# A change to a kernel

A Trainium2 kernel in Tile for eight cores. Each change is traced through the code before it is run; then its result is given, and at the end why.

## The inputs

From the reference program:

~~~python
D_MODEL = 4096
BATCH = 1
SEQ = 256
DEPTH = 1
CHUNK = 64
GMLP_BLOCK = 128
GMLP_WIDTH = D_MODEL // 2
GMLP_GROUP_DIM = 128
GMLP_GROUPS = GMLP_WIDTH // GMLP_GROUP_DIM
DN_WIDTH = D_MODEL // 2
DN_HEAD_DIM = 128
DN_HEADS = DN_WIDTH // DN_HEAD_DIM
CONV_WIDTH = 4
NORM_EPS = 1e-6
IN_SIZES = (GMLP_WIDTH, GMLP_WIDTH, GMLP_WIDTH, 3 * DN_WIDTH, DN_WIDTH, DN_HEADS, DN_HEADS, D_MODEL, D_MODEL)
N_IN_COLS = 3 * GMLP_WIDTH + 4 * DN_WIDTH + 2 * DN_HEADS + 2 * D_MODEL
kernel_name = "hybrid_gmlp_gated_deltanet_trunk"
_first_inputs = setup_float32
_narrow_inputs = setup_float32
~~~

The reference program's inputs, by name, type and shape, before any split over the cores:

~~~text
x: bfloat16 [1, 256, 4096]
norm_g: bfloat16 [1, 4096]
w_in: bfloat16 [1, 4096, 22560]
conv_w: bfloat16 [1, 4, 6144]
a_log: bfloat16 [1, 16]
dt_bias: bfloat16 [1, 16]
dn_norm_g: bfloat16 [1, 128]
ln_g: bfloat16 [1, 2048]
ln_b: bfloat16 [1, 2048]
w_s: bfloat16 [1, 16, 128, 128]
b_s: bfloat16 [1, 16, 128]
w_br_gmlp: bfloat16 [1, 2048, 4096]
w_br_dn: bfloat16 [1, 2048, 4096]
w_out: bfloat16 [1, 4096, 4096]
final_g: bfloat16 [4096]
~~~

## The kernel

This version passes the check below.

~~~python
import concourse.bass as bass
import concourse.tile as tile
from concourse import mybir
from contextlib import ExitStack
BF = mybir.dt.bfloat16
F32 = mybir.dt.float32
AF = mybir.ActivationFunctionType
OP = mybir.AluOpType
AX = mybir.AxisListType
ALL8 = ("core_a", "core_b", "hbm")
EPS = 1e-6
RG = [list(range(8))]
def input_shard_spec():
    return {
        "x": (None, None, ALL8),
        "norm_g": (None, ALL8),
        "w_s": (None, ALL8, None, None),
        "b_s": (None, ALL8, None),
        "ln_g": (None, ALL8),
        "ln_b": (None, ALL8),
        "a_log": (None, ALL8),
        "dt_bias": (None, ALL8),
        "w_br_gmlp": (None, None, ALL8),
        "w_br_dn": (None, None, ALL8),
        "w_out": (None, None, ALL8),
        "final_g": (ALL8,),
    }
def kernel(tc, ins, outs):
    nc = tc.nc
    out = outs[0]
    V, S, G, T = nc.vector, nc.scalar, nc.gpsimd, nc.tensor
    x = ins["x"][0]
    w_in = ins["w_in"][0]
    pid_v = nc.vector.partition_id()
    with ExitStack() as es:
        cst = es.enter_context(tc.sbuf_pool(name="cst", bufs=1))
        wp = es.enter_context(tc.sbuf_pool(name="wp", bufs=9))
        sb = es.enter_context(tc.sbuf_pool(name="sb", bufs=1))
        tmp_es = ExitStack()
        tmp = tmp_es.enter_context(tc.sbuf_pool(name="tmp", bufs=1))
        xp_es = ExitStack()
        xp = xp_es.enter_context(tc.sbuf_pool(name="xp", bufs=1))
        def rsqrt(out, ap, add):
            G.tensor_scalar(out=out, in0=ap, scalar1=add, scalar2=None, op0=OP.add)
            G.tensor_tensor(out=out, in0=out, in1=mhalf[:, 0:ap.shape[1]], op=OP.pow)
        def ag(dst, src):
            with tc.collective(replica_groups=RG, shared_outs=[dst], sems=1) as cc:
                inc = cc.remote_dma_broadcast_einops(dst, src, remote_sem=cc.sems[0], repeat="R p f -> S p R f")
                cc.wait_inc(cc.sems[0], inc, acquire=[dst])
        xs = sb.tile([128, 2, 512], BF, name="xs")
        xv = x.rearrange("(t p) d -> p t d", p=128)
        hT = [sb.tile([128, 8, 256], BF, name="hT%d" % j) for j in range(4)]
        mine = [xp.tile([128, 256], BF, name="mine%d" % j) for j in range(4)]
        part = xp.tile([128, 66], F32, name="part")
        part_all = xp.tile([128, 8, 66], F32, name="part_all")
        win = w_in.rearrange("(k p) c -> p k c", p=128)
        def hk(k):
            return hT[k % 4][:, k // 4, :]
        wA = []
        def load_wA(i):
            w = wp.tile([128, 4, 3, 256], BF, name="w", tag="w")
            k0 = 16 * (i % 2) + i // 2
            for n in range(4):
                if i == 1 and n == 0:
                    V.tensor_copy(w[0:1, n, 0, 0:1], mine[0][0:1, 0:1])
                nc.sync.dma_start(
                    out=w[:, n, :, :],
                    in_=win[:, k0 + 4 * n, 6144:12288].rearrange("p (s c) -> p s c", s=3)[:, :, bass.ds(pid * 256, 256)])
            wA.append(w)
        gk = cst.tile([128, 4], BF, name="gk")
        nc.sync.dma_start(out=gk[:], in_=ins["norm_g"].rearrange("o (k p) -> p (o k)", p=128))
        pid = nc.sync.partition_id()
        S.dma_start(out=xs[:, :, 0:128], in_=xv[:, :, 0:128])
        S.dma_start(out=xs[:, :, 128:512], in_=xv[:, :, 128:512])
        wba = cst.tile([128, 4, 32], BF, name="wba")
        pid_s = nc.scalar.partition_id()
        S.dma_start(out=wba[:], in_=win[:, bass.ds(pid_s * 4, 4), 14336:14368])
        cwt = cst.tile([24, 128], BF, name="cwt")
        alb = cst.tile([128, 2], BF, name="alb")
        dtb = cst.tile([128, 2], BF, name="dtb")
        def load_small():
            cw = ins["conv_w"][0]
            for s in range(3):
                for b in range(2):
                    nc.sync.dma_start(out=cwt[(s * 2 + b) * 4:(s * 2 + b) * 4 + 4, :],
                                      in_=cw[:, bass.ds(pid * 256 + (s * 2048 + b * 128), 128)])
            nc.sync.dma_start(out=alb[:], in_=ins["a_log"][0:1, :].broadcast_to([128, 2]))
            nc.sync.dma_start(out=dtb[:], in_=ins["dt_bias"][0:1, :].broadcast_to([128, 2]))
        def p_in(c0, nk, width, i, dyn):
            return lambda: win[:, i * nk:(i + 1) * nk, bass.ds(pid * dyn + c0, width)]
        def p_loc(src, i):
            v = src.rearrange("(k p) c -> p k c", p=128)
            return lambda: v[:, i * 8:(i + 1) * 8, :]
        PIECES = []
        for c0 in (12288, 4096, 2048, 0):
            PIECES += [((16, 256), p_in(c0, 16, 256, i, 256)) for i in range(2)]
        for c0 in (14368, 18464):
            PIECES += [((8, 512), p_in(c0, 8, 512, i, 512)) for i in range(4)]
        for src, n in ((ins["w_br_gmlp"][0], 2), (ins["w_br_dn"][0], 2), (ins["w_out"][0], 4)):
            PIECES += [((8, 512), p_loc(src, i)) for i in range(n)]
        loaded = []
        def load_to(n):
            while len(loaded) < min(n, len(PIECES)):
                (nk, width), src = PIECES[len(loaded)]
                w = wp.tile([128, nk, width], BF, name="w", tag="w")
                h = nk // 2 if not loaded else nk
                for k in range(0, nk, h):
                    nc.sync.dma_start(out=w[:, k:k + h, :], in_=src()[:, k:k + h, :])
                loaded.append(w)
        def wpiece(i, ahead=7):
            load_to(i + 1 + ahead)
            return loaded[i]
        man_es = ExitStack()
        man_es.enter_context(tc.manual_schedule(engines={mybir.EngineType.PE, mybir.EngineType.DVE}))
        man_io = ExitStack()
        man_io.enter_context(tc.manual_schedule(engines={mybir.EngineType.Pool, mybir.EngineType.SP}))
        warm = cst.tile([128, 256], BF, name="warm")
        V.memset(warm[:], 0.0)
        idb = cst.tile([128, 128], BF, name="idb")
        G.memset(idb[:], 0.0)
        G.affine_select(out=idb[:], in_=idb[:], compare_op=OP.not_equal, fill=1.0, base=0,
                        pattern=[[-1, 128]], channel_multiplier=1)
        mhalf = cst.tile([128, 8], F32, name="mhalf")
        G.memset(mhalf[:], -0.5)
        onesf = cst.tile([128, 128], F32, name="onesf")
        G.memset(onesf[:], 1.0)
        idf = cst.tile([128, 128], F32, name="idf")
        G.tensor_copy(idf[:], idb[:])
        gT = cst.tile([128, 4], F32, name="gT")
        cwT = cst.tile([128, 24], F32, name="cwT")
        rstd = cst.tile([128, 2], F32, name="rstd")
        rstdh = cst.tile([128, 2], F32, name="rstdh")
        RB = cst.tile([128, 256], F32, name="RB")
        cp = tmp.tile([128, 3, 2, 260], BF, name="cp")
        G.memset(cp[:, :, :, 0:4], 0.0)
        onesb = cst.tile([128, 128], BF, name="onesb")
        G.memset(onesb[:], 1.0)
        upf = cst.tile([128, 128], BF, name="upf")
        G.affine_select(out=upf[:], in_=onesb[:], compare_op=OP.is_ge, fill=0.0, base=0,
                        pattern=[[1, 128]], channel_multiplier=-1)
        slf = cst.tile([128, 128], BF, name="slf")
        G.affine_select(out=slf[:], in_=onesb[:], compare_op=OP.is_gt, fill=0.0, base=0,
                        pattern=[[-1, 128]], channel_multiplier=1)
        msk = cst.tile([128, 2, 128], F32, name="msk")
        G.affine_select(out=msk[:, 0, :], in_=onesf[:], compare_op=OP.is_gt, fill=0.0, base=0,
                        pattern=[[1, 128]], channel_multiplier=-1)
        lvl = cst.tile([128, 7, 128], BF, name="lvl")
        blk = cst.tile([128, 8, 128], BF, name="blk")
        def blocks(l):
            s = 1 << l
            nb = 128 // s
            v = blk[:, l, :].rearrange("p (b s) -> p b s", s=s)
            G.affine_select(out=v, in_=onesb[:].rearrange("p (b s) -> p b s", s=s), compare_op=OP.is_ge, fill=0.0,
                            base=0, pattern=[[-s, nb], [0, s]], channel_multiplier=1)
            G.affine_select(out=v, in_=v, compare_op=OP.is_ge, fill=0.0, base=s - 1,
                            pattern=[[s, nb], [0, s]], channel_multiplier=-1)
        psM = es.enter_context(tc.psum_pool(name="psM", bufs=4, reuse_waits="tile"))
        psD = es.enter_context(tc.psum_pool(name="psD", bufs=3, reuse_waits="tile"))
        psT = es.enter_context(tc.psum_pool(name="psT", bufs=1, reuse_waits="tile"))
        def dtile(shape, dt=F32):
            return psD.tile(shape, dt, name="dn", tag="dn")
        def mtile(shape, dt=F32):
            return psM.tile(shape, dt, name="mm", tag="mm")
        acc = {n: mtile([128, 2, 256]) for n in ("q", "k", "vd")}
        wm = psT.tile([128, 256], F32, name="pt", tag="pt")
        def warm_up(n):
            for i in range(n):
                T.matmul(wm[:], lhsT=warm[:, 0:128], rhs=warm[:], start=True, stop=True)
        def xpose(j):
            tp = dtile([128, 256], BF)
            for t in range(2):
                T.transpose(tp[:, t * 128:(t + 1) * 128], xs[:, t, j * 128:(j + 1) * 128], idb[:])
            V.tensor_scalar(out=mine[j][:], in0=tp[:], scalar1=gT[:, j:j + 1], scalar2=None, op0=OP.mult)
        def mmA(i0, i1):
            for i in range(i0, i1):
                for m, n in enumerate(("q", "k", "vd")):
                    for b in range(2):
                        T.matmul(acc[n][:, b, :], lhsT=wA[i // 4][:, i % 4, m, b * 128:(b + 1) * 128],
                                 rhs=hT[i // 8][:, i % 8, :], start=False, stop=i == 31,
                                 skip_group_check=True)
        def mmH(t):
            for i in range(4):
                for m, n in enumerate(("q", "k", "vd")):
                    for b in range(2):
                        T.matmul(acc[n][:, b, t * 128:(t + 1) * 128], lhsT=wA[0][:, i, m, b * 128:(b + 1) * 128],
                                 rhs=hT[0][:, i, t * 128:(t + 1) * 128], start=i == 0 and b == 0 and t == 0, stop=False,
                                 skip_group_check=True)
        def ba_part():
            accb = dtile([128, 2, 32])
            for j in range(4):
                for t in range(2):
                    T.matmul(accb[:, t, :], lhsT=mine[j][:, t * 128:(t + 1) * 128], rhs=wba[:, j, :],
                             start=j == 0 and t == 0, stop=j == 3, skip_group_check=True)
            V.tensor_copy(part[:, 2:66], accb[:].rearrange("p t c -> p (t c)"))
        def masks():
            V.tensor_copy(msk[:, 1, :], upf[:])
            V.tensor_copy(blk[:, 0, :], idf[:])
            V.tensor_copy(blk[:, 7, :], onesb[:])
            for l in range(7):
                V.tensor_tensor(out=lvl[:, l, :], in0=blk[:, l + 1, :], in1=blk[:, l, :], op=OP.subtract)
                V.tensor_tensor(out=lvl[:, l, :], in0=lvl[:, l, :], in1=msk[:, 0, :], op=OP.mult)
        def row_scales():
            V.tensor_reduce(out=rstd[:], in_=part_all[:, :, 0:2].rearrange("p r t -> p t r"), op=OP.add, axis=AX.X)
            rsqrt(rstd[:], rstd[:], EPS)
            rh = tmp.tile([128, 2], BF, name="rh")
            rp = tmp.tile([128, 2, 2], F32, name="rp")
            V.tensor_copy(rh[:], rstd[:])
            V.tensor_copy(rp[:, 0, :], rh[:])
            V.tensor_tensor(out=rp[:, 1, :], in0=rstd[:], in1=rp[:, 0, :], op=OP.subtract)
            dgr = tmp.tile([128, 2, 2, 128], BF, name="dgr")
            for m in range(2):
                for t in range(2):
                    V.tensor_scalar(out=dgr[:, m, t, :], in0=idb[:], scalar1=rp[:, m, t:t + 1], scalar2=None, op0=OP.mult)
            V.tensor_scalar(out=rstdh[:], in0=rstd[:], scalar1=0.5, scalar2=None, op0=OP.mult)
            return dgr
        beta = tmp.tile([128, 2, 2], F32, name="beta")
        gp = tmp.tile([128, 2, 4], BF, name="gp")
        gU = tmp.tile([128, 2, 4, 128], BF, name="gU")
        def decay_terms():
            ba = tmp.tile([128, 2, 2, 2], F32, name="ba")
            for t in range(2):
                for q in range(2):
                    V.tensor_reduce(out=ba[:, t, q, :],
                                    in_=part_all[:, :, bass.ds(pid_v * 2 + (2 + t * 32 + q * 16), 2)].rearrange("p r h -> p h r"),
                                    op=OP.add, axis=AX.X)
            ya = tmp.tile([128, 2, 2], F32, name="ya")
            yb = tmp.tile([128, 2, 2], F32, name="yb")
            gl = tmp.tile([128, 2, 2], F32, name="gl")
            ea = tmp.tile([128, 2], F32, name="ea")
            S.activation(out=ea[:], in_=alb[:], func=AF.Exp)
            for t in range(2):
                V.scalar_tensor_tensor(out=ya[:, t, :], in0=ba[:, t, 1, :], scalar=rstd[:, t:t + 1], in1=dtb[:],
                                       op0=OP.mult, op1=OP.add)
            V.scalar_tensor_tensor(out=yb[:], in0=ya[:], scalar=-1.0, in1=ya[:], op0=OP.mult, op1=OP.min)
            S.activation(out=yb[:], in_=yb[:], func=AF.Exp)
            S.activation(out=yb[:], in_=yb[:], func=AF.Ln, bias=1.0)
            for t in range(2):
                V.tensor_scalar(out=beta[:, t, :], in0=ba[:, t, 0, :], scalar1=rstd[:, t:t + 1], scalar2=None, op0=OP.mult)
            V.scalar_tensor_tensor(out=gl[:], in0=ya[:], scalar=0.0, in1=yb[:], op0=OP.max, op1=OP.add)
            for t in range(2):
                V.scalar_tensor_tensor(out=gl[:, t, :], in0=gl[:, t, :], scalar=-1.0, in1=ea[:], op0=OP.mult, op1=OP.mult)
            glf = gl[:].rearrange("p t h -> p (t h)")
            V.tensor_copy(gp[:, 0, :], glf)
            V.tensor_tensor(out=gp[:, 1, :], in0=glf, in1=gp[:, 0, :], op=OP.subtract)
            gpf = tmp.tile([128, 2, 4], F32, name="gpf")
            V.tensor_copy(gpf[:], gp[:])
            for m in range(2):
                for c in range(4):
                    V.tensor_scalar(out=gU[:, m, c, :], in0=upf[:], scalar1=gpf[:, m, c:c + 1], scalar2=None, op0=OP.mult)
        with tc.collective(replica_groups=RG, shared_outs=[h[:] for h in hT] + [part_all[:]], sems=6) as cc:
            def cast(n, dst, src):
                return cc.remote_dma_broadcast_einops(dst, src, remote_sem=cc.sems[n], repeat="R p f -> S p R f")
            def await_cast(n, inc, dst):
                cc.wait_inc(cc.sems[n], inc, acquire=[dst])
            warm_up(14)
            V.tensor_copy(gT[:], gk[:])
            xpose(0)
            incs = [cast(5 * t, hT[0][:, :, t * 128:(t + 1) * 128], mine[0][:, t * 128:(t + 1) * 128]) for t in range(2)]
            wm = psT.tile([128, 256], F32, name="pt", tag="pt")
            warm_up(6)
            for i in range(8):
                load_wA(i)
                if i == 4:
                    load_small()
            load_to(1)
            for t in range(2):
                await_cast(5 * t, incs[t], hT[0][:, :, t * 128:(t + 1) * 128])
            sqj = xp.tile([128, 512], BF, name="sqj")
            for t in range(2):
                S.activation(out=sqj[:], in_=xs[:, t, :], func=AF.Square, scale=1.0 / 64, accum_out=part[:, t:t + 1])
            mmH(0)
            xpose(1)
            mmH(1)
            inc = cast(1, hT[1][:], mine[1][:])
            blocks(1)
            blocks(2)
            await_cast(1, inc, hT[1][:])
            mmA(4, 8)
            xpose(2)
            inc = cast(2, hT[2][:], mine[2][:])
            for l in range(3, 7):
                blocks(l)
            await_cast(2, inc, hT[2][:])
            mmA(8, 16)
            xpose(3)
            inc3 = cast(3, hT[3][:], mine[3][:])
            mmA(16, 17)
            ba_part()
            inc4 = cast(4, part_all[:], part[:])
            await_cast(3, inc3, hT[3][:])
            await_cast(4, inc4, part_all[:])
            masks()
            mmA(17, 24)
            load_to(2)
            ws = cst.tile([128, 2, 128], BF, name="ws")
            nc.sync.dma_start(out=ws[:], in_=ins["w_s"][0].rearrange("g p q -> p g q"))
            bs = cst.tile([128, 2, 128], BF, name="bs")
            nc.sync.dma_start(out=bs[:], in_=ins["b_s"][0:1, :, :].broadcast_to([128, 2, 128]))
            lng = cst.tile([128, 256], BF, name="lng")
            lnb = cst.tile([128, 256], BF, name="lnb")
            nc.sync.dma_start(out=lng[:], in_=ins["ln_g"].partition_broadcast(128) if hasattr(ins["ln_g"], "partition_broadcast") else ins["ln_g"][0:1, :].broadcast_to([128, 256]))
            nc.sync.dma_start(out=lnb[:], in_=ins["ln_b"][0:1, :].broadcast_to([128, 256]))
            fg = cst.tile([128, 512], BF, name="fg")
            nc.sync.dma_start(out=fg[:], in_=ins["final_g"].rearrange("(o c) -> o c", o=1).broadcast_to([128, 512]))
            dng = cst.tile([128, 1], BF, name="dng")
            nc.sync.dma_start(out=dng[:], in_=ins["dn_norm_g"].rearrange("o e -> e o"))
            cw_ps = psT.tile([128, 24], BF, name="pt", tag="pt")
            T.transpose(cw_ps[:], cwt[:], idb[0:24, 0:24])
            V.tensor_copy(cwT[:], cw_ps[:])
            mmA(24, 30)
            dgr = row_scales()
            rb_ps = psT.tile([128, 2, 128], F32, name="pt", tag="pt")
            for m in range(2):
                T.matmul(rb_ps[:], lhsT=onesb[:], rhs=dgr[:, m, :, :], start=m == 0, stop=m == 1)
            S.copy(RB[:], rb_ps[:])
            decay_terms()
            mmA(30, 32)
        rbb = RB[:].unsqueeze(1).broadcast_to([128, 2, 256])
        man_io.close()
        xp_es.close()
        tmp2 = tmp_es.enter_context(tc.sbuf_pool(name="tmp2", bufs=1, reuse_waits="tile"))
        yd_all = sb.tile([128, 8, 512], BF, name="yd_all")
        szd = sb.tile([128, 2, 256], BF, name="szd")
        shared = {}
        def delta_net():
            cv = tmp2.tile([128, 3, 2, 256], F32, name="cv")
            sT = tmp2.tile([128, 3, 2, 256], BF, name="sT")
            def conv(i, n):
                V.tensor_tensor(out=cp[:, i, :, 4:260], in0=acc[n][:], in1=rbb, op=OP.mult)
                for b in range(2):
                    c0 = (i * 2 + b) * 4
                    V.tensor_scalar(out=cv[:, i, b, :], in0=cp[:, i, b, 4:260], scalar1=cwT[:, c0 + 3:c0 + 4], scalar2=None, op0=OP.mult)
                    for j in range(3):
                        V.scalar_tensor_tensor(out=cv[:, i, b, :], in0=cp[:, i, b, 1 + j:257 + j],
                                               scalar=cwT[:, c0 + j:c0 + j + 1], in1=cv[:, i, b, :], op0=OP.mult, op1=OP.add)
                S.activation(out=sT[:, i, :, :], in_=cv[:, i, :, :], func=AF.Silu)
            conv(1, "k")
            dt_ps = dtile([128, 4, 128])
            yield 2.9
            T.matmul(dt_ps[:], lhsT=slf[:], rhs=gU[:, 0, :, :], start=True, stop=False)
            T.matmul(dt_ps[:], lhsT=slf[:], rhs=gU[:, 1, :, :], start=False, stop=True)
            EM = tmp2.tile([128, 4, 2, 128], F32, name="EM")
            ex = tmp2.tile([128, 4, 128], F32, name="ex")
            S.activation(out=ex[:], in_=dt_ps[:], func=AF.Exp)
            for m in range(2):
                G.tensor_tensor(out=EM[:, :, m, :], in0=ex[:], in1=msk[:, m:m + 1, :].broadcast_to([128, 4, 128]), op=OP.mult)
            gc_ps = dtile([128, 2, 4])
            for i, tri in enumerate((upf, slf)):
                for m in range(2):
                    T.matmul(gc_ps[:, i, :], lhsT=tri[:], rhs=gp[:, m, :], start=i == 0 and m == 0, stop=m == 1,
                             skip_group_check=True)
            gam = tmp2.tile([128, 2, 4], F32, name="gam")
            S.activation(out=gam[:], in_=gc_ps[:], func=AF.Exp)
            S.activation(out=beta[:], in_=beta[:], func=AF.Tanh, scale=0.5)
            V.tensor_scalar(out=beta[:], in0=beta[:], scalar1=0.5, scalar2=0.5, op0=OP.mult, op1=OP.add)
            betaf = beta[:].rearrange("p t h -> p (t h)")
            tok = tmp2.tile([128, 3, 4, 128], BF, name="tok")
            def to_tok(i):
                tps = psT.tile([128, 4, 128], BF, name="pt", tag="pt")
                for t in range(2):
                    for h in range(2):
                        T.transpose(tps[:, t * 2 + h, :], sT[:, i, h, t * 128:(t + 1) * 128], idb[:])
                S.copy(tok[:, i, :, :], tps[:])
            conv(0, "q")
            yield 4.2
            to_tok(1)
            conv(2, "vd")
            yield 4.4
            to_tok(0)
            sq = tmp2.tile([128, 8, 128], F32, name="sq")
            tokf = tok[:].rearrange("p i c d -> p (i c) d")
            V.tensor_tensor(out=sq[:], in0=tokf[:, 0:8, :], in1=tokf[:, 0:8, :], op=OP.mult)
            rn = tmp2.tile([128, 8], F32, name="rn")
            V.tensor_reduce(out=rn[:], in_=sq[:], op=OP.add, axis=AX.X)
            rsqrt(rn[:], rn[:], EPS)
            rq, rk = rn[:, 0:4], rn[:, 4:8]
            V.tensor_scalar(out=rq, in0=rq, scalar1=128.0 ** -0.5, scalar2=None, op0=OP.mult)
            sc = tmp2.tile([128, 4, 4], F32, name="sc")
            V.tensor_tensor(out=sc[:, 0, :], in0=rk, in1=betaf, op=OP.mult)
            V.tensor_tensor(out=sc[:, 1, :], in0=rq, in1=gam[:, 0, :], op=OP.mult)
            V.tensor_tensor(out=sc[:, 2, :], in0=sc[:, 0, :], in1=gam[:, 0, :], op=OP.mult)
            V.tensor_tensor(out=sc[:, 3, :], in0=rk, in1=gam[:, 1, :], op=OP.mult)
            dg = tmp2.tile([128, 4, 4, 128], BF, name="dg")
            bv = tmp2.tile([128, 4, 128], BF, name="bv")
            kd = tmp2.tile([128, 2, 128], BF, name="kd")
            bgk = tmp2.tile([128, 2, 128], BF, name="bgk")
            kq = tmp2.tile([128, 4, 4, 128], BF, name="kq")
            LA = tmp2.tile([128, 4, 2, 128], BF, name="LA")
            for c in range(4):
                V.tensor_scalar(out=dg[:, c, 0, :], in0=idb[:], scalar1=rk[:, c:c + 1], scalar2=None, op0=OP.mult)
                V.tensor_scalar(out=dg[:, c, 1, :], in0=idb[:], scalar1=sc[:, 0, c:c + 1], scalar2=None, op0=OP.mult)
                V.tensor_scalar(out=dg[:, c, 2, :], in0=idb[:], scalar1=rq[:, c:c + 1], scalar2=None, op0=OP.mult)
                if c >= 2:
                    V.tensor_scalar(out=dg[:, c, 3, :], in0=idb[:], scalar1=sc[:, 1, c:c + 1], scalar2=None, op0=OP.mult)
            yield 4.4
            to_tok(2)
            yield 4.2
            for c in range(4):
                n = 4 if c >= 2 else 3
                yield 0.3
                kps = dtile([128, 4, 128])
                T.matmul(kps[:, 0:2, :], lhsT=tok[:, 1, c, :], rhs=dg[:, c, 0:2, :], start=True, stop=True)
                T.matmul(kps[:, 2:n, :], lhsT=tok[:, 0, c, :], rhs=dg[:, c, 2:n, :], start=True, stop=True, skip_group_check=True)
                S.copy(kq[:, c, 0:n, :], kps[:, 0:n, :])
                yield 1.3
                lps = dtile([128, 2, 128])
                T.matmul(lps[:], lhsT=kq[:, c, 0, :], rhs=kq[:, c, 1:3, :], start=True, stop=True)
                V.tensor_tensor(out=LA[:, c, :, :], in0=lps[:], in1=EM[:, c, :, :], op=OP.mult)
                V.tensor_scalar(out=bv[:, c, :], in0=tok[:, 2, c, :], scalar1=betaf[:, c:c + 1], scalar2=None, op0=OP.mult)
                if c < 2:
                    V.tensor_scalar(out=kd[:, c, :], in0=tok[:, 1, c, :], scalar1=sc[:, 3, c:c + 1], scalar2=None, op0=OP.mult)
                else:
                    V.tensor_scalar(out=bgk[:, c - 2, :], in0=tok[:, 1, c, :], scalar1=sc[:, 2, c:c + 1], scalar2=None, op0=OP.mult)
            BL = tmp2.tile([128, 6, 4, 128], BF, name="BL")
            TT = tmp2.tile([128, 2, 4, 128], BF, name="TT")
            TN = tmp2.tile([128, 2, 4, 128], BF, name="TN")
            XX = tmp2.tile([128, 4, 128], BF, name="XX")
            def lm(l):
                return lvl[:, l:l + 1, :].broadcast_to([128, 4, 128])
            V.tensor_tensor(out=XX[:], in0=LA[:, :, 0, :], in1=lm(0), op=OP.mult)
            V.tensor_tensor(out=TT[:, 0, :, :], in0=idb[:].unsqueeze(1).broadcast_to([128, 4, 128]), in1=XX[:], op=OP.subtract)
            for l in range(1, 7):
                V.tensor_tensor(out=BL[:, l - 1, :, :], in0=LA[:, :, 0, :], in1=lm(l), op=OP.mult)
            yield 3.0
            tps = psT.tile([128, 4, 128], BF, name="pt", tag="pt")
            for c in range(4):
                T.transpose(tps[:, c, :], TT[:, 0, c, :], idb[:])
            V.tensor_copy(TN[:, 0, :, :], tps[:])
            cur = 0
            for l in range(1, 7):
                yield 1.6
                xps = dtile([128, 4, 128])
                for c in range(4):
                    T.matmul(xps[:, c, :], lhsT=BL[:, l - 1, c, :], rhs=TN[:, cur, c, :], start=c == 0, stop=True, skip_group_check=True)
                XX = tmp2.tile([128, 4, 128], BF, name="XX")
                S.copy(XX[:], xps[:])
                yield 0.9
                if l < 6:
                    p1 = dtile([128, 4, 128])
                    for c in range(4):
                        T.matmul(p1[:, c, :], lhsT=TT[:, cur, c, :], rhs=XX[:, c, :], start=c == 0, stop=True, skip_group_check=True)
                    V.tensor_tensor(out=TN[:, 1 - cur, :, :], in0=TN[:, cur, :, :], in1=p1[:], op=OP.subtract)
                p2 = dtile([128, 4, 128])
                for c in range(4):
                    T.matmul(p2[:, c, :], lhsT=XX[:, c, :], rhs=TT[:, cur, c, :], start=c == 0, stop=True, skip_group_check=True)
                V.tensor_tensor(out=TT[:, 1 - cur, :, :], in0=TT[:, cur, :, :], in1=p2[:], op=OP.subtract)
                cur = 1 - cur
            TTf = TT[:, cur, :, :]
            yield 1.2
            kc_ps = dtile([128, 2, 128])
            u0_ps = dtile([128, 2, 128])
            for h in range(2):
                T.matmul(u0_ps[:, h, :], lhsT=TTf[:, h, :], rhs=bv[:, h, :], start=h == 0, stop=True, skip_group_check=True)
            W0 = tmp2.tile([128, 2, 128], BF, name="W0")
            S.copy(W0[:], u0_ps[:])
            for h in range(2):
                T.matmul(kc_ps[:, h, :], lhsT=bgk[:, h, :], rhs=TTf[:, 2 + h, :], start=h == 0, stop=True, skip_group_check=True)
            KC = tmp2.tile([128, 2, 128], BF, name="KC")
            V.tensor_scalar(out=KC[:], in0=kc_ps[:], scalar1=-1.0, scalar2=None, op0=OP.mult)
            yield 0.9
            s_ps = dtile([128, 2, 128])
            for h in range(2):
                T.matmul(s_ps[:, h, :], lhsT=kd[:, h, :], rhs=W0[:, h, :], start=h == 0, stop=True, skip_group_check=True)
            S1 = tmp2.tile([128, 2, 128], BF, name="S1")
            S.copy(S1[:], s_ps[:])
            yield 0.8
            w1_ps = dtile([128, 2, 128])
            for h in range(2):
                T.matmul(w1_ps[:, h, :], lhsT=TTf[:, 2 + h, :], rhs=bv[:, 2 + h, :], start=h == 0, stop=False, skip_group_check=True)
            for h in range(2):
                T.matmul(w1_ps[:, h, :], lhsT=KC[:, h, :], rhs=S1[:, h, :], start=False, stop=True, skip_group_check=True)
            W1 = tmp2.tile([128, 2, 128], BF, name="W1")
            S.copy(W1[:], w1_ps[:])
            yield 0.8
            o_ps = dtile([128, 4, 128])
            for h in range(2):
                T.matmul(o_ps[:, h, :], lhsT=LA[:, h, 1, :], rhs=W0[:, h, :], start=h == 0, stop=True, skip_group_check=True)
            for h in range(2):
                T.matmul(o_ps[:, 2 + h, :], lhsT=kq[:, 2 + h, 3, :], rhs=S1[:, h, :], start=False, stop=False, skip_group_check=True)
                T.matmul(o_ps[:, 2 + h, :], lhsT=LA[:, 2 + h, 1, :], rhs=W1[:, h, :], start=False, stop=True, skip_group_check=True)
            osb = tmp2.tile([128, 4, 128], F32, name="osb")
            S.copy(osb[:], o_ps[:])
            osq = tmp2.tile([128, 4, 128], F32, name="osq")
            V.tensor_tensor(out=osq[:], in0=osb[:], in1=osb[:], op=OP.mult)
            ro = tmp2.tile([128, 4], F32, name="ro")
            V.tensor_reduce(out=ro[:], in_=osq[:], op=OP.add, axis=AX.X)
            V.tensor_scalar(out=ro[:], in0=ro[:], scalar1=1.0 / 128, scalar2=None, op0=OP.mult)
            rsqrt(ro[:], ro[:], EPS)
            on = tmp2.tile([128, 4, 128], BF, name="on")
            for c in range(4):
                V.tensor_scalar(out=on[:, c, :], in0=osb[:, c, :], scalar1=ro[:, c:c + 1], scalar2=None, op0=OP.mult)
            yield 6.0
            ops_ = psT.tile([128, 2, 256], BF, name="pt", tag="pt")
            for t in range(2):
                for h in range(2):
                    T.transpose(ops_[:, h, t * 128:(t + 1) * 128], on[:, t * 2 + h, :], idb[:])
            ydT = sb.tile([128, 2, 256], BF, name="ydT")
            V.tensor_tensor(out=ydT[:], in0=ops_[:], in1=szd[:], op=OP.mult)
            ag(yd_all[:], ydT[:].rearrange("p a b -> p (a b)"))
        vg = sb.tile([128, 2, 256], BF, name="vg")
        bnst = sb.tile([128, 2, 6], F32, name="bnst")
        stat = sb.tile([128, 2, 2], F32, name="stat")
        st_all = sb.tile([128, 8, 4], F32, name="st_all")
        vl = sb.tile([128, 2, 256], BF, name="vl")
        gu = sb.tile([128, 2, 256], BF, name="gu")
        uz = sb.tile([128, 2, 256], BF, name="uz")
        ygT = sb.tile([128, 2, 256], BF, name="ygT")
        yg_all = sb.tile([128, 8, 512], BF, name="yg_all")
        gates = [sb.tile([128, 2, 512], BF, name="gt%d" % i) for i in range(2)]
        def seg_w(p0):
            ps = mtile([128, 2, 256])
            shared["ps"] = ps
            for i in range(2):
                w = wpiece(p0 + i)
                for k in range(16):
                    r = i * 16 + k
                    for b in range(2):
                        T.matmul(ps[:, b, :], lhsT=w[:, k, b * 128:(b + 1) * 128], rhs=hk(r),
                                 start=r == 0 and b == 0, stop=r == 31, skip_group_check=True)
                        yield 0.1313
        def filler():
            yield from seg_w(0)
            zs = sb.tile([128, 2, 256], F32, name="zs")
            V.tensor_tensor(out=zs[:], in0=shared["ps"][:], in1=rbb, op=OP.mult)
            S.activation(out=szd[:], in_=zs[:], func=AF.Silu)
            G.tensor_scalar(out=szd[:], in0=szd[:], scalar1=dng[:], scalar2=None, op0=OP.mult)
            tpw = psT.tile([128, 2, 128], BF, name="pt", tag="pt")
            for g in range(2):
                T.transpose(tpw[:, g, :], ws[:, g, :], idb[:])
            S.copy(wsT[:], tpw[:])
            G.memset(wsT[64:128, :, 0:64], 0.0)
            yield from seg_w(2)
            zg = sb.tile([128, 2, 256], F32, name="zs")
            V.tensor_tensor(out=zg[:], in0=shared["ps"][:], in1=rbb, op=OP.mult)
            S.activation(out=uz[:], in_=zg[:], func=AF.Silu)
            v_ps = mtile([128, 2, 256])
            for i in range(2):
                w = wpiece(4 + i)
                for k in range(16):
                    r = i * 16 + k
                    for t in range(2):
                        T.matmul(v_ps[:, t, :], lhsT=hk(r)[:, t * 128:(t + 1) * 128], rhs=w[:, k, :],
                                 start=r == 0 and t == 0, stop=r == 31, skip_group_check=True)
                        yield 0.1313
            for t in range(2):
                S.activation(out=vg[:, t, :], in_=v_ps[:, t, :], func=AF.Gelu, scale=rstd[:, t:t + 1])
                V.bn_stats(out=bnst[:, t, :], in_=vg[:, t, :])
                V.bn_aggr(out=stat[:, t, :], in_=bnst[:, t, :])
            n = 0
            for c in seg_w(6):
                n += 1
                yield c
                if n == 16:
                    ag(st_all[:], stat[:].rearrange("p a b -> p (a b)"))
            us = sb.tile([128, 2, 256], F32, name="zs")
            V.tensor_tensor(out=us[:], in0=shared["ps"][:], in1=rbb, op=OP.mult)
            S.activation(out=gu[:], in_=us[:], func=AF.Gelu)
            V.tensor_tensor(out=uz[:], in0=uz[:], in1=gu[:], op=OP.mult)
            n = 0
            for gi in range(2):
                gps = [mtile([128, 512]) for _ in range(2)]
                for i in range(4):
                    w = wpiece(8 + gi * 4 + i)
                    for k in range(8):
                        r = i * 8 + k
                        for t in range(2):
                            T.matmul(gps[t][:], lhsT=hk(r)[:, t * 128:(t + 1) * 128], rhs=w[:, k, :],
                                     start=r == 0, stop=r == 31)
                            n += 1
                            yield 0.2626
                            if n == 40:
                                norm_v()
                            if n == 84:
                                mix()
                for t in range(2):
                    S.activation(out=gates[gi][:, t, :], in_=gps[t][:], func=AF.Tanh, scale=rstdh[:, t:t + 1])
        wsT = sb.tile([128, 2, 128], BF, name="wsT")
        def norm_v():
            sr = sb.tile([128, 2, 2, 8], F32, name="sr")
            G.tensor_copy(sr[:], st_all[:].rearrange("p r (t s) -> p t s r", t=2))
            mu = sb.tile([128, 2], F32, name="mu")
            rl = sb.tile([128, 2], F32, name="rl")
            dm = sb.tile([128, 2, 8], F32, name="dm")
            def mean(out, v):
                for n in (4, 2):
                    G.tensor_tensor(out=v[:, :, 0:n], in0=v[:, :, 0:n], in1=v[:, :, n:2 * n], op=OP.add)
                G.tensor_tensor(out=out.unsqueeze(2), in0=v[:, :, 0:1], in1=v[:, :, 1:2], op=OP.add)
                G.tensor_scalar(out=out, in0=out, scalar1=0.125, scalar2=None, op0=OP.mult)
            G.tensor_copy(dm[:], sr[:, :, 0, :])
            mean(mu[:], dm[:])
            for t in range(2):
                G.tensor_scalar(out=dm[:, t, :], in0=sr[:, t, 0, :], scalar1=mu[:, t:t + 1], scalar2=None, op0=OP.subtract)
            G.tensor_tensor(out=dm[:], in0=dm[:], in1=dm[:], op=OP.mult)
            G.tensor_tensor(out=dm[:], in0=dm[:], in1=sr[:, :, 1, :], op=OP.add)
            mean(rl[:], dm[:])
            rsqrt(rl[:], rl[:], EPS)
            for t in range(2):
                G.tensor_scalar(out=vl[:, t, :], in0=vg[:, t, :], scalar1=mu[:, t:t + 1], scalar2=rl[:, t:t + 1],
                                op0=OP.subtract, op1=OP.mult)
                G.tensor_tensor(out=vl[:, t, :], in0=vl[:, t, :], in1=lng[:], op=OP.mult)
                G.tensor_tensor(out=vl[:, t, :], in0=vl[:, t, :], in1=lnb[:], op=OP.add)
        def mix():
            mx_ps = psT.tile([128, 2, 256], F32, name="pt", tag="pt")
            for g in range(2):
                for t in range(2):
                    T.matmul(mx_ps[:, g, t * 128:(t + 1) * 128], lhsT=vl[:, t, g * 128:(g + 1) * 128], rhs=wsT[:, g, :],
                             start=g == 0 and t == 0, stop=True, skip_group_check=True)
            mxb = sb.tile([128, 2, 2, 128], F32, name="mxb")
            V.tensor_tensor(out=mxb[:], in0=mx_ps[:].rearrange("p g (t q) -> p g t q", t=2),
                            in1=bs[:].unsqueeze(2).broadcast_to([128, 2, 2, 128]), op=OP.add)
            V.tensor_tensor(out=ygT[:], in0=mxb[:].rearrange("p g t q -> p g (t q)"), in1=uz[:], op=OP.mult)
            ag(yg_all[:], ygT[:].rearrange("p a b -> p (a b)"))
        fl = filler()
        def fill_for(us):
            while us > 0:
                c = next(fl, None)
                if c is None:
                    return
                us -= c
        for us_ in delta_net():
            fill_for(us_)
        fill_for(1e9)
        tmp_es.close()
        late = es.enter_context(tc.sbuf_pool(name="late", bufs=1, reuse_waits="tile"))
        man_es.close()
        man_es.enter_context(tc.manual_schedule(engines={mybir.EngineType.PE, mybir.EngineType.DVE,
                                                         mybir.EngineType.Activation, mybir.EngineType.Pool}))
        load_to(len(PIECES))
        wbr = [loaded[16:18], loaded[18:20]]
        wo = loaded[20:24]
        m_all = [late.tile([128, 8, 512], BF, name="m_all%d" % t) for t in range(2)]
        mg = late.tile([128, 2, 512], F32, name="mg")
        md = late.tile([128, 2, 512], F32, name="md")
        mb = late.tile([128, 2, 512], BF, name="mb")
        def branch(t, bi, lo=0, hi=16, yps=None):
            ya_, dst = ((yg_all, mg), (yd_all, md))[bi]
            if yps is None:
                yps = mtile([128, 512])
            for kk in range(lo, hi):
                T.matmul(yps[:], lhsT=ya_[:, kk // 2, (kk % 2) * 256 + t * 128:(kk % 2) * 256 + t * 128 + 128],
                         rhs=wbr[bi][kk // 8][:, kk % 8, :], start=kk == 0, stop=kk == 15)
            if hi == 16:
                V.scalar_tensor_tensor(out=dst[:, t, :], in0=gates[bi][:, t, :], scalar=1.0, in1=yps[:],
                                       op0=OP.add, op1=OP.mult)
                if bi == 1:
                    V.tensor_tensor(out=mb[:, t, :], in0=mg[:, t, :], in1=md[:, t, :], op=OP.add)
            return yps
        mT = [late.tile([128, 512], BF, name="mT%d" % t) for t in range(2)]
        def merge_t(t):
            mps = psT.tile([128, 4, 128], BF, name="pt", tag="pt")
            for b in range(4):
                T.transpose(mps[:, b, :], mb[:, t, b * 128:(b + 1) * 128], idb[:])
            V.tensor_copy(mT[t][:], mps[:].rearrange("p a b -> p (a b)"))
        def merge_ag(t):
            ag(m_all[t][:], mT[t][:])
        def proj(ps, t, k0, k1, c0, c1):
            for kk in range(k0, k1):
                T.matmul(ps, lhsT=m_all[t][:, kk // 4, (kk % 4) * 128:(kk % 4) * 128 + 128],
                         rhs=wo[kk // 8][:, kk % 8, c0:c1], start=kk == 0, stop=kk == 31)
        epst = late.tile([128, 1], F32, name="epst")
        V.memset(epst[:], EPS)
        rf = [late.tile([128, 1], F32, name="rf%d" % t) for t in range(2)]
        ov = [out[0, t * 128:(t + 1) * 128, :].rearrange("p (r c) -> p r c", r=8) for t in range(2)]
        cuts = ((0, 0, 384), (0, 384, 512), (1, 0, 256), (1, 256, 384), (1, 384, 512))
        rcv = [late.tile([128, 8, (c1 - c0) // 2 + 1], F32, name="rcv%d%d" % (t, c0)) for t, c0, c1 in cuts]
        def send(cc, ps, i):
            t, c0, c1 = cuts[i]
            n = c1 - c0
            yf = late.tile([128, n], F32, name="yf%d" % i)
            V.scalar_tensor_tensor(out=yf[:], in0=ps, scalar=0.5, in1=xs[:, t, c0:c1], op0=OP.mult, op1=OP.add)
            snd = late.tile([128, n // 2 + 1], F32, name="snd%d" % i)
            ysq = late.tile([128, n], BF, name="ysq%d" % i)
            S.activation(out=ysq[:], in_=yf[:], func=AF.Square, scale=1.0 / 64, accum_out=snd[:, n // 2:n // 2 + 1])
            V.tensor_tensor(out=snd[:, 0:n // 2].bitcast(BF), in0=yf[:], in1=fg[:, c0:c1], op=OP.mult)
            return cc.remote_dma_broadcast_einops(rcv[i][:], snd[:], remote_sem=cc.sems[i], repeat="R p f -> S p R f")
        def row_sum(i):
            ss = late.tile([128, 1], F32, name="ss%d" % i)
            n = rcv[i].shape[2]
            V.tensor_reduce(out=ss[:], in_=rcv[i][:, :, n - 1:n], op=OP.add, axis=AX.XY)
            return ss
        def scale_of(t, sums):
            acc = sums[0]
            for ss in sums[1:]:
                V.tensor_tensor(out=acc[:], in0=acc[:], in1=ss[:], op=OP.add)
            S.activation(out=rf[t][:], in_=acc[:], func=AF.Sqrt, bias=epst[:])
            V.reciprocal(rf[t][:], rf[t][:])
        fo = [late.tile([128, 8, 512], BF, name="fo%d" % t) for t in range(2)]
        def store(t, r0, r1, eng, act=()):
            rs_ = slice(r0, r1)
            for i in (4, 3, 2) if t else (1, 0):
                _, c0, c1 = cuts[i]
                src = rcv[i][:, rs_, 0:(c1 - c0) // 2].bitcast(BF)
                if i in act:
                    S.activation(out=fo[t][:, rs_, c0:c1], in_=src, func=AF.Copy, scale=rf[t][:])
                else:
                    V.tensor_scalar(out=fo[t][:, rs_, c0:c1], in0=src, scalar1=rf[t][:], scalar2=None, op0=OP.mult)
            eng.dma_start(out=ov[t][:, rs_, :], in_=fo[t][:, rs_, :])
        branch(0, 0)
        branch(0, 1)
        yp = branch(1, 0, 0, 8)
        merge_t(0)
        merge_ag(0)
        branch(1, 0, 8, 16, yp)
        branch(1, 1)
        with tc.collective(replica_groups=RG, shared_outs=[m_all[1][:]] + [r[:] for r in rcv], sems=6) as cc:
            def finish_piece(i):
                t, c0, c1 = cuts[i]
                p = mtile([128, c1 - c0])
                proj(p[:], t, 0, 32, c0, c1)
                incs.append(send(cc, p[:], i))
            incs = []
            po = mtile([128, 384])
            proj(po[:], 0, 0, 10, 0, 384)
            merge_t(1)
            inc = cc.remote_dma_broadcast_einops(m_all[1][:], mT[1][:], remote_sem=cc.sems[5], repeat="R p f -> S p R f")
            proj(po[:], 0, 10, 32, 0, 384)
            cc.wait_inc(cc.sems[5], inc, acquire=[m_all[1][:]])
            incs.append(send(cc, po[:], 0))
            finish_piece(1)
            p = mtile([128, 256])
            proj(p[:], 1, 0, 32, 0, 256)
            for i in range(2):
                cc.wait_inc(cc.sems[i], incs[i], acquire=[rcv[i][:]])
            scale_of(0, [row_sum(0), row_sum(1)])
            store(0, 0, 4, nc.sync)
            incs.append(send(cc, p[:], 2))
            finish_piece(3)
            finish_piece(4)
            store(0, 4, 8, nc.sync)
            sums = []
            for i in range(2, 5):
                cc.wait_inc(cc.sems[i], incs[i], acquire=[rcv[i][:]])
                sums.append(row_sum(i))
            scale_of(1, sums)
        store(1, 0, 1, nc.sync)
        store(1, 1, 4, nc.scalar, act=(4, 3))
        store(1, 4, 8, nc.sync, act=(4, 3))
        man_es.close()
~~~

## The check

Each version is built for the chip and then run in the instruction-level simulator with its race detector on. The run must end, and the outputs must be finite and agree with the reference within bounds. A version can fail by a data race, a semaphore race, a deadlock, NaN or inf, wrong values, a read of memory that it has not written, or a refusal by the build. The simulator fills memory that was never written with NaN and refuses most reads of bytes that still belong to an earlier tile. Tile gives a tile its slot at its first write; tiles of one tag take their slots in the order in which the code first writes them, while other ready work may be reordered; a deadlock over slots is found when the kernel is built.

## Change 1, to the kernel above

~~~diff
--- before.py
+++ after.py
@@ -178,8 +178,8 @@
                         T.matmul(acc[n][:, b, :], lhsT=wA[i // 4][:, i % 4, m, b * 128:(b + 1) * 128],
                                  rhs=hT[i // 8][:, i % 8, :], start=False, stop=i == 31,
                                  skip_group_check=True)
-        def mmH(t):
-            for i in range(4):
+        def mmH(t, i0, i1):
+            for i in range(i0, i1):
                 for m, n in enumerate(("q", "k", "vd")):
                     for b in range(2):
                         T.matmul(acc[n][:, b, t * 128:(t + 1) * 128], lhsT=wA[0][:, i, m, b * 128:(b + 1) * 128],
@@ -216,13 +216,14 @@
         beta = tmp.tile([128, 2, 2], F32, name="beta")
         gp = tmp.tile([128, 2, 4], BF, name="gp")
         gU = tmp.tile([128, 2, 4, 128], BF, name="gU")
-        def decay_terms():
-            ba = tmp.tile([128, 2, 2, 2], F32, name="ba")
+        def ba_sums():
             for t in range(2):
                 for q in range(2):
                     V.tensor_reduce(out=ba[:, t, q, :],
                                     in_=part_all[:, :, bass.ds(pid_v * 2 + (2 + t * 32 + q * 16), 2)].rearrange("p r h -> p h r"),
                                     op=OP.add, axis=AX.X)
+        ba = tmp.tile([128, 2, 2, 2], F32, name="ba")
+        def decay_terms():
             ya = tmp.tile([128, 2, 2], F32, name="ya")
             yb = tmp.tile([128, 2, 2], F32, name="yb")
             gl = tmp.tile([128, 2, 2], F32, name="gl")
@@ -260,17 +261,17 @@
             warm_up(6)
             for i in range(8):
                 load_wA(i)
-                if i == 4:
-                    load_small()
+            load_small()
             load_to(1)
             for t in range(2):
                 await_cast(5 * t, incs[t], hT[0][:, :, t * 128:(t + 1) * 128])
             sqj = xp.tile([128, 512], BF, name="sqj")
             for t in range(2):
                 S.activation(out=sqj[:], in_=xs[:, t, :], func=AF.Square, scale=1.0 / 64, accum_out=part[:, t:t + 1])
-            mmH(0)
+            mmH(0, 0, 2)
             xpose(1)
-            mmH(1)
+            mmH(0, 2, 4)
+            mmH(1, 0, 4)
             inc = cast(1, hT[1][:], mine[1][:])
             blocks(1)
             blocks(2)
@@ -304,17 +305,17 @@
             nc.sync.dma_start(out=fg[:], in_=ins["final_g"].rearrange("(o c) -> o c", o=1).broadcast_to([128, 512]))
             dng = cst.tile([128, 1], BF, name="dng")
             nc.sync.dma_start(out=dng[:], in_=ins["dn_norm_g"].rearrange("o e -> e o"))
-            cw_ps = psT.tile([128, 24], BF, name="pt", tag="pt")
-            T.transpose(cw_ps[:], cwt[:], idb[0:24, 0:24])
-            V.tensor_copy(cwT[:], cw_ps[:])
             mmA(24, 30)
             dgr = row_scales()
             rb_ps = psT.tile([128, 2, 128], F32, name="pt", tag="pt")
             for m in range(2):
                 T.matmul(rb_ps[:], lhsT=onesb[:], rhs=dgr[:, m, :, :], start=m == 0, stop=m == 1)
             S.copy(RB[:], rb_ps[:])
-            decay_terms()
+            ba_sums()
             mmA(30, 32)
+            cw_ps = psT.tile([128, 24], BF, name="pt", tag="pt")
+            T.transpose(cw_ps[:], cwt[:], idb[0:24, 0:24])
+            V.tensor_copy(cwT[:], cw_ps[:])
         rbb = RB[:].unsqueeze(1).broadcast_to([128, 2, 256])
         man_io.close()
         xp_es.close()
@@ -335,8 +336,22 @@
                                                scalar=cwT[:, c0 + j:c0 + j + 1], in1=cv[:, i, b, :], op0=OP.mult, op1=OP.add)
                 S.activation(out=sT[:, i, :, :], in_=cv[:, i, :, :], func=AF.Silu)
             conv(1, "k")
+            tok = tmp2.tile([128, 3, 4, 128], BF, name="tok")
+            def to_tok(i):
+                tps = psT.tile([128, 4, 128], BF, name="pt", tag="pt")
+                for t in range(2):
+                    for h in range(2):
+                        T.transpose(tps[:, t * 2 + h, :], sT[:, i, h, t * 128:(t + 1) * 128], idb[:])
+                S.copy(tok[:, i, :, :], tps[:])
+            conv(0, "q")
+            yield 4.9
+            to_tok(1)
+            decay_terms()
+            conv(2, "vd")
+            yield 4.4
+            to_tok(0)
             dt_ps = dtile([128, 4, 128])
-            yield 2.9
+            yield 3.6
             T.matmul(dt_ps[:], lhsT=slf[:], rhs=gU[:, 0, :, :], start=True, stop=False)
             T.matmul(dt_ps[:], lhsT=slf[:], rhs=gU[:, 1, :, :], start=False, stop=True)
             EM = tmp2.tile([128, 4, 2, 128], F32, name="EM")
@@ -354,19 +369,6 @@
             S.activation(out=beta[:], in_=beta[:], func=AF.Tanh, scale=0.5)
             V.tensor_scalar(out=beta[:], in0=beta[:], scalar1=0.5, scalar2=0.5, op0=OP.mult, op1=OP.add)
             betaf = beta[:].rearrange("p t h -> p (t h)")
-            tok = tmp2.tile([128, 3, 4, 128], BF, name="tok")
-            def to_tok(i):
-                tps = psT.tile([128, 4, 128], BF, name="pt", tag="pt")
-                for t in range(2):
-                    for h in range(2):
-                        T.transpose(tps[:, t * 2 + h, :], sT[:, i, h, t * 128:(t + 1) * 128], idb[:])
-                S.copy(tok[:, i, :, :], tps[:])
-            conv(0, "q")
-            yield 4.2
-            to_tok(1)
-            conv(2, "vd")
-            yield 4.4
-            to_tok(0)
             sq = tmp2.tile([128, 8, 128], F32, name="sq")
             tokf = tok[:].rearrange("p i c d -> p (i c) d")
             V.tensor_tensor(out=sq[:], in0=tokf[:, 0:8, :], in1=tokf[:, 0:8, :], op=OP.mult)
@@ -392,7 +394,7 @@
                 V.tensor_scalar(out=dg[:, c, 2, :], in0=idb[:], scalar1=rq[:, c:c + 1], scalar2=None, op0=OP.mult)
                 if c >= 2:
                     V.tensor_scalar(out=dg[:, c, 3, :], in0=idb[:], scalar1=sc[:, 1, c:c + 1], scalar2=None, op0=OP.mult)
-            yield 4.4
+            yield 4.0
             to_tok(2)
             yield 4.2
             for c in range(4):
@@ -402,7 +404,7 @@
                 T.matmul(kps[:, 0:2, :], lhsT=tok[:, 1, c, :], rhs=dg[:, c, 0:2, :], start=True, stop=True)
                 T.matmul(kps[:, 2:n, :], lhsT=tok[:, 0, c, :], rhs=dg[:, c, 2:n, :], start=True, stop=True, skip_group_check=True)
                 S.copy(kq[:, c, 0:n, :], kps[:, 0:n, :])
-                yield 1.3
+                yield 1.8 if c == 0 else 1.3
                 lps = dtile([128, 2, 128])
                 T.matmul(lps[:], lhsT=kq[:, c, 0, :], rhs=kq[:, c, 1:3, :], start=True, stop=True)
                 V.tensor_tensor(out=LA[:, c, :, :], in0=lps[:], in1=EM[:, c, :, :], op=OP.mult)
~~~

### Trace

1. The diff, hunk by hunk.
 - `mmH(t)` becomes `mmH(t, i0, i1)`. It touches the three `acc` PSUM tiles, `wA[0]` and `hT[0]`.
 - `decay_terms` is split. `ba_sums` keeps the four reductions of `part_all` into `ba`, and `ba` becomes a `tmp` tile of the outer scope.
 - `load_small()` moves from inside the `load_wA` loop (i == 4) to after it, on the SP queue. It writes `cwt`, `alb`, `dtb`.
 - `mmH(0)` is cut in two around `xpose(1)`, which uses a `psD` slot and `mine[1]`.
 - The `cw_ps` transpose moves behind `rb_ps` and `mmA(30, 32)`. Both use tag `pt` in `psT`, with one slot.
 - `decay_terms()` moves into `delta_net`, after the collective and after `xp_es.close()`.
 - `tok`, `to_tok`, `conv(0)`, `to_tok(1)`, `conv(2)` and `to_tok(0)` move ahead of `dt_ps`. Several yield values change.

2. Accumulation in the split `mmH`. Is the start flag still raised once per bank, and first? The condition is `start=i == 0 and b == 0 and t == 0`. `mmH(0, 0, 2)` runs i=0,1, so the flag is up at i=0, b=0 for each of q, k, vd. `mmH(0, 2, 4)` runs i=2,3 with no flag, and `mmH(1, 0, 4)` has t=1, so no flag either. As the Trainium skill's PSUM page states, a flagged matmul clears the written bits of its whole 2 KiB bank, and later unflagged ones overwrite clear elements and add to set ones. Each acc tile is 2×256 fp32, exactly one bank, so the columns of b=1 and t=1 are overwritten first and then summed. All 24 t=0 matmuls and 24 t=1 matmuls are still issued once each.

3. Can `xpose(1)` in the middle disturb those bits? A 2-byte transpose clears bits in the bank it writes. Its target is `tp = dtile(...)` in `psD`, a different tile and so a different bank from the `psM` accumulators. The result goes to `mine[1]`, which `cast(1, ...)` reads after all three calls. No bank is shared.

4. `load_small` after the loop. `wp` has 9 slots; eight `load_wA` calls take 8 and `load_to(1)` takes the ninth, so none of them waits for a release. The copy at i == 1 needs `mine[0]`, made earlier by `xpose(0)`. The six `cwt` DMAs fill rows 0 to 23, and their only reader, `T.transpose(cw_ps[:], cwt[:], ...)`, is much later and is tracked through the tile. `alb` and `dtb` are read in `decay_terms`, later still. `load_to(2)` waits for the release of `wA[0]`, whose last reader is in `mmH`; that PE work does not depend on `load_to(2)`. No circle forms on SP.

5. The one-slot tag `pt`. New order: `wm`, second `wm`, `rb_ps`, `cw_ps`, then `to_tok(1)`. `rb_ps` is last read by `S.copy(RB[:], rb_ps[:])`, written in the code before the first write of `cw_ps`. `cw_ps` is last read by `V.tensor_copy(cwT[:], cw_ps[:])`, before any later `pt` tile. PE therefore waits at the `cw_ps` transpose for an ACT copy that waits only for the rb matmuls, earlier on PE. On DVE, the copy to `cwT` follows `ba_sums`, and its PE predecessors `mmA(30, 32)` need nothing from later DVE work. `conv(1, "k")` reads `cwT` after that copy on the same manual queue, with Tile adding the read-after-write wait.

6. Who writes what `decay_terms` reads? `ba` is created before `ba_sums()` is called and is held in `tmp`, which stays open until `tmp_es.close()`. `ba_sums()` reads `part_all` while `xp` is open and after `await_cast(4, inc4, part_all[:])`, so no read of `part_all` follows `xp_es.close()`. The closure names `ba`, `pid_v`, `beta`, `gp`, `gU`, `rstd` are all bound before use.

7. Late `tmp` tiles: `ya`, `yb`, `gl`, `ea`, `gpf` are now first created after `tmp2` has been opened above `tmp`. Could the pool overlap `tmp2`? The printed code already makes tiles in `sb` (`yd_all`, `zs`) after `tmp` and `tmp2` are open, so a lower pool may take tiles late. The same set of `tmp` tiles with the same sizes is requested as before; the SBUF sum does not grow.

8. Reuse of `xp` bytes by `tmp2`. Its tiles first write after `ba_sums` in DVE order, and the pool has `reuse_waits="tile"`, so former readers such as the outgoing casts are waited for.

9. Data order in `delta_net`. `conv(1)` and `conv(0)` write `sT[:,1]` and `sT[:,0]`. `to_tok(1)` follows both, `to_tok(0)` follows `conv(2)`, and `to_tok(2)` stays after the `dg` loop. `sq` reads `tokf[:, 0:8, :]`, slots 0 and 1, both filled. `dt_ps` matmuls read `gU` after `decay_terms()` has written all eight blocks; `gc_ps` reads `gp`. The Tanh on `beta` follows the beta writes in `decay_terms`, and `betaf` is bound before `sc` uses it. The moved definitions name nothing not yet bound.

10. Does the new pacing let the filler meet a slot or value too early? `seg_w` costs 64 × 0.1313 = 8.4 µs. The first yields are 4.9 and 4.4, so `zs`, `tpw` and the start of `seg_w(2)` land in the second yield, after `conv(2)`. The fourth `psM` slot serves the first `seg_w`; the second needs a released one, and by then all three convs precede it on DVE, so all three acc tiles are freed without help from later PE work. `tpw` follows `to_tok(1)`'s `S.copy`. Next, `v_ps` starts near 16.8, during the 4.0 yield; its slot is free.

11. The later end. `mix()` comes after about 33.6 + 84 × 0.2626 = 55.7 µs of filler; the yields now sum to about 55.7, and each overshoot adds to the filler consumed. It should therefore fall within the last 6.0 yield; nothing depends on that exactly. If it falls elsewhere, `mx_ps` is written and read within `mix` with no yield between, and every other `pt` tile is likewise closed before its next yield, so no interleaving holds the slot. `szd` is made in the first filler segment, well before `ydT`. All eight cores trace the same order of `ag` calls.

12. ACT order. ACT is not in the manual set here, and its new inputs, Exp and Ln on `ea` and `yb`, depend only on DVE instructions placed ahead of their DVE consumers. The DVE queue stalls there but the ACT work it awaits needs nothing later on DVE. `yield 1.8 if c == 0 else 1.3` yields a number in both cases.

13. Weighing. No sum, flag or operand changes value, and each moved read has its writer ahead of it. The riskiest new access is `decay_terms` running after `xp` has closed, because its source `part_all` lived there; it is closed by `ba_sums()` standing before `xp_es.close()` with `ba` in `tmp`. The next is the swapped one-slot `pt` order, closed by `S.copy(RB[:], rb_ps[:])`. What remains is the builder's placement of late `tmp` tiles, which `sb` already exercises. A pass is expected.

Verdict before the run: it passes the check (chance of passing: 90 in 100).

### Result

The version passed the check.

## Why change 1 passed

A near version deadlocked:

~~~text
concourse.bass_interp.DeadlockException: Deadlock detected!
Tile w_803 (needed by I-804, InstDMACopy from kernel.py::108) is waiting for a slot of tag 'w' (without tag= or offset=, a tile's tag is its name) of pool 'wp' (bufs=9); all of that tag's slots are held by w_500, w_626, w_628, w_630, w_632, w_634, w_636, w_670, w_762.
If the tiles on a line above must be live at the same time, raise bufs= for their tag or give some of them another tag.
Core 0, ins I-584, BassTilePoolBoundary (release boundary of pool xp) from kernel.py::319 deadlocked waiting for instruction I-687, InstTensorReduce from kernel.py::223 to complete in instruction I-584
[cut]
~~~

From that version to this one:

~~~diff
--- before.py
+++ after.py
@@ -217,6 +217,5 @@
         gp = tmp.tile([128, 2, 4], BF, name="gp")
         gU = tmp.tile([128, 2, 4, 128], BF, name="gU")
-        def decay_terms():
-            ba = tmp.tile([128, 2, 2, 2], F32, name="ba")
+        def ba_sums():
             for t in range(2):
                 for q in range(2):
@@ -224,4 +223,6 @@
                                     in_=part_all[:, :, bass.ds(pid_v * 2 + (2 + t * 32 + q * 16), 2)].rearrange("p r h -> p h r"),
                                     op=OP.add, axis=AX.X)
+        ba = tmp.tile([128, 2, 2, 2], F32, name="ba")
+        def decay_terms():
             ya = tmp.tile([128, 2, 2], F32, name="ya")
             yb = tmp.tile([128, 2, 2], F32, name="yb")
@@ -311,4 +312,5 @@
                 T.matmul(rb_ps[:], lhsT=onesb[:], rhs=dgr[:, m, :, :], start=m == 0, stop=m == 1)
             S.copy(RB[:], rb_ps[:])
+            ba_sums()
             mmA(30, 32)
             cw_ps = psT.tile([128, 24], BF, name="pt", tag="pt")
~~~

The change moves `decay_terms()` behind `conv(1, "k")` and `conv(0, "q")`, and so behind `xp_es.close()`. The four reductions that `decay_terms` held before the change read `part_all`, a tile of pool `xp`, and that read is where the move could most easily break.

The near version still held the reductions inside `decay_terms`. Its message says the release boundary of pool `xp`, I-584, waits for I-687, an `InstTensorReduce`. By the line numbers in the diff above, line 223 of the near version is `V.tensor_reduce(out=ba[:, t, q, :],` in `decay_terms`, and line 319 is `xp_es.close()`. The lines that differ move exactly those reductions ahead of the close.

The part of the message shown does not print what waits for the boundary, so that link is read from the code. `tmp2` is opened after the close, and its tiles such as `cv` are written by the convolutions on DVE. DVE is under `manual_schedule`, so it keeps code order. The convolutions likely wait for the boundary, the boundary waits for the reductions, and the reductions stand behind the convolutions.

The passing version calls `ba_sums()` before `mmA(30, 32)` and `xp_es.close()`, and keeps the sums in `ba`, a `tmp` tile open until `tmp_es.close()`. The boundary then waits only for work ahead of it.

The `w` line of the message, where `w_803` lacks a slot, is likely a consequence: stalled work would keep earlier pieces from being released. The rule that a pool's boundary waits for its tiles' readers comes from the message.

On a chip. No chip run of this version is shown, and a pass in the simulator leaves that open.

The trace in hindsight. Step 6 decided it, quoting `ba_sums()` before `xp_es.close()` and `ba` in `tmp`; step 13 ranked that access first. Neither spelled out that the alternative is a deadlock through the in-order DVE queue.

Step 12 is false in "depend only on DVE instructions": the Exp into `ea` reads `alb`, which an SP DMA fills, and the Ln reads the output of an ACT Exp. Nothing turns on it.

The other numbers recount: 24 matmuls per half, 64 × 0.1313 = 8.4, yields of 55.7, and `mix` at 33.6 + 22.1 = 55.7. The pass settles step 7's guess that `tmp` tiles may be first written after `tmp2` opens, and the `pt` order of step 5.

To carry over. When a block of work on an engine in manual order is moved behind the close of a pool, check that no instruction in it still reads a tile of that pool while earlier instructions on the same engine write tiles of the pool opened after it.
